# A change to a kernel

A Trainium2 kernel in raw Bass. Each change is traced through the code before it is run; then its result is given, and at the end why.

## The inputs

From the reference program:

~~~python
D_MODEL = 1024
BATCH = 1
SEQ = 256
DEPTH = 2
HEAD_DIM = 64
NSA_HEADS = 8
NSA_KV_HEADS = 2
NSA_GROUP = NSA_HEADS // NSA_KV_HEADS
NSA_WIDTH = NSA_HEADS * HEAD_DIM
KV_WIDTH = NSA_KV_HEADS * HEAD_DIM
CMP_LEN = 32
CMP_STRIDE = 16
CMP_HIDDEN = 2 * HEAD_DIM
SEL_BLOCK = 64
N_SELECT = 16
WINDOW = 512
Q_BLOCK = 128
MASK_VALUE = -1e30
SEL_FORCE = 1e6
CONV_WIDTH = 256
CONV_K = 3
HGRN_HEADS = 4
HGRN_WIDTH = HGRN_HEADS * HEAD_DIM
HGRN_CHUNK = 64
LB_FLOOR = 1e-30
MIX_WIDTH = NSA_WIDTH + CONV_WIDTH + HGRN_WIDTH
ROPE_THETA = 10000.0
MEM_LEN = 256
CROSS_HEADS = 4
CROSS_WIDTH = CROSS_HEADS * HEAD_DIM
N_GROUPS = 4
EXPERTS_PER_GROUP = 8
N_EXPERTS = N_GROUPS * EXPERTS_PER_GROUP
EXPERT_TOP_K = 2
D_EXPERT = 512
RMS_EPS = 1e-6
IN_SIZES = (NSA_WIDTH, KV_WIDTH, KV_WIDTH, KV_WIDTH, KV_WIDTH, KV_WIDTH, KV_WIDTH, NSA_HEADS * 3,
            CONV_WIDTH, CONV_WIDTH, CONV_WIDTH, HGRN_WIDTH, HGRN_WIDTH, HGRN_WIDTH, HGRN_WIDTH)
IN_WIDTH = sum(IN_SIZES)
def setup_inputs(seed: int = 0) -> dict:
    key = jax.random.key(seed)
    ks = jax.random.split(key, 24)
    f32 = jnp.float32
    def nrm(k, shape, scale):
        return jax.random.normal(k, shape, f32) * scale
    def gain(k, shape):
        return 1.0 + 0.1 * jax.random.normal(k, shape, f32)
    D = D_MODEL
    return {
        'x': nrm(ks[0], (BATCH, SEQ, D), 1.0),
        'mem': nrm(ks[1], (BATCH, MEM_LEN, D), 1.0),
        'w_in': nrm(ks[2], (DEPTH, D, IN_WIDTH), D ** -0.5),
        'conv_w': nrm(ks[3], (DEPTH, CONV_K, CONV_WIDTH), CONV_K ** -0.5),
        'cmp_pe': nrm(ks[4], (DEPTH, 2, CMP_LEN, HEAD_DIM), 0.02),
        'cmp_w1': nrm(ks[5], (DEPTH, 2, CMP_LEN * HEAD_DIM, CMP_HIDDEN), (CMP_LEN * HEAD_DIM) ** -0.5),
        'cmp_w2': nrm(ks[6], (DEPTH, 2, CMP_HIDDEN, HEAD_DIM), CMP_HIDDEN ** -0.5),
        'hgrn_lb_logits': nrm(ks[7], (DEPTH, HGRN_WIDTH), 1.0),
        'hgrn_norm': gain(ks[8], (DEPTH, HGRN_WIDTH)),
        'w_out': nrm(ks[9], (DEPTH, MIX_WIDTH, D), MIX_WIDTH ** -0.5),
        'cross_wq': nrm(ks[10], (DEPTH, D, CROSS_WIDTH), D ** -0.5),
        'cross_wkv': nrm(ks[11], (DEPTH, D, 2 * CROSS_WIDTH), D ** -0.5),
        'cross_wo': nrm(ks[12], (DEPTH, CROSS_WIDTH, D), CROSS_WIDTH ** -0.5),
        'router_group_w': nrm(ks[13], (DEPTH, D, N_GROUPS), D ** -0.5),
        'router_group_b': nrm(ks[14], (DEPTH, N_GROUPS), 0.01),
        'router_expert_w': nrm(ks[15], (DEPTH, D, N_EXPERTS), D ** -0.5),
        'router_expert_b': nrm(ks[16], (DEPTH, N_EXPERTS), 0.01),
        'expert_w_gate_up': nrm(ks[17], (DEPTH, N_EXPERTS, D, 2 * D_EXPERT), D ** -0.5),
        'expert_w_down': nrm(ks[18], (DEPTH, N_EXPERTS, D_EXPERT, D), D_EXPERT ** -0.5),
        'norm_mix': gain(ks[19], (DEPTH, D)),
        'norm_cross': gain(ks[20], (DEPTH, D)),
        'norm_mem': gain(ks[21], (DEPTH, D)),
        'norm_ffn': gain(ks[22], (DEPTH, D)),
        'norm_final': gain(ks[23], (D,)),
    }
def setup_inputs(seed=0):
    import zlib
    import numpy as np
    out = dict(_drawn_inputs(seed))
    spreads = {}
    factors = {'cmp_pe': 2.998, 'router_group_b': 4.522}
    for name, (base, spread) in spreads.items():
        noise = np.random.default_rng([zlib.crc32(name.encode()), seed]).standard_normal(out[name].shape)
        drawn = base * np.exp(spread * noise) if base else spread * noise
        out[name] = jnp.asarray(drawn.astype(out[name].dtype))
    for name, factor in factors.items():
        out[name] = (out[name] * factor).astype(out[name].dtype)
    return out
~~~

## The kernel

This version passes the check below. Parts that the changes do not touch are left out, as marked.

~~~python
from contextlib import ExitStack
import concourse.bass as bass
from concourse import mybir
F32 = mybir.dt.float32
BF16 = mybir.dt.bfloat16
U8 = mybir.dt.uint8
I32 = mybir.dt.int32
ALU = mybir.AluOpType
ACT = mybir.ActivationFunctionType
AX = mybir.AxisListType.X
P = 128
D = 1024
EPS = 1e-6
LB_FLOOR = 1e-30
HD = 64
KV = 2
GRP = 4
NCMP = 16
TOP_IDX = 1000.0
SLOTS = 32
BLOCKS = 3
ROWS = BLOCKS * SLOTS
# ... lines 23 to 25 left out
GROUPS = [(br, tt, i, n) for tt, heads in enumerate((((0, 4),), ((0, 2), (2, 2)))) for br in ("sel", "win")
          for i, n in heads]
NN = len(GROUPS)
GROUPS += [("cross", tt, 0, 2) for tt in range(2)]
NG = len(GROUPS)
USES = {
    0: ["xT1", "dg_0", "lv1_0", "lv2_0", "lv4_0", "lv8_0", "cc", "lv16_0", "lv32_0", "ch", "lv64_0", "off_0",
        "wo0", "wo2", "yT0", "cq0", "yT2", "co0", "co2", "zT0", "zT2"],
    1: ["xT2", "dg_1", "lv1_1", "lv2_1", "lv4_1", "cb", "lv8_1", "lv16_1", "hg", "lv32_1", "lv64_1", "off_1", "hi",
        "wo1", "wo3", "yT1", "yT3", "cq1", "co1", "co3", "zT1", "zT3", "pos"],
    2: ["memk", "xT3", "cmph", "vwgl", "cmp_s_0"] + [f"s{n}_0" for n in range(NN)] + ["av"]
       + [f"s{n}_0" for n in range(NN, NG)],
    3: ["xT0", "hf", "ksvs", "cmpo", "cmp_s_1"] + [f"s{n}_1" for n in range(NG)],
    4: ["hq", "hidT", "rk", "cmp_t"] + [f"t{n}_0" for n in range(NG)],
    5: ["ckv", "rq0"] + [f"t{n}_1" for n in range(NN)] + ["hot"] + [f"t{n}_1" for n in range(NN, NG)],
    6: ["q0", "rq1", "o6", "xo0", "rt"],
    7: ["q1", "kw", "o7", "memv", "xo1"],
}
PLACE = {name: (b, n) for b, names in USES.items() for n, name in enumerate(names)}
DVE_STEPS, POOL_STEPS = 162, 23
N_UNITS = 12
W2_AT = 8 * (C_CB - C_KW)
UNIT_COLS = [2048, 4096, 4096, 4096, 4096, W2_AT + 128, 4096, 4096, 2048, 4096, 4096, 4096]
LAST_USE = ["memk", "hq", "ksvs", "q1", "cmph", "cmpo", "cc", "hi", "hg", "wo2", "wo3", "co3"]
# ... lines 50 to 56 left out
def hymba(nc, L, x, mem, w_units, w_gu, w_dn, norm_final,
          params, lb_logits, consts, masks, out):
    T = 256
    DEPTH = L
    E = w_gu.shape[1]
    PAIRS = E // 2
# ... lines 63 to 65 left out
    with ctx:
        def sb(name, shape, dt=F32):
            return ctx.enter_context(nc.sbuf_tensor(name, shape, dt))
        def sem(name):
            return ctx.enter_context(nc.semaphore(name))
        banks = [ctx.enter_context(nc.psum_tensor(f"bank{b}", [P, 512], F32)) for b in range(8)]
        h = sb("h", [P, 2, 1024])
        memT = sb("memT", [P, 8, 256])
# ... lines 74 to 80 stand in the diff
        lbf = sb("lbf", [P, DEPTH, 2])
        oml = sb("oml", [P, DEPTH, 2])
        small = sb("small", [P, 254])
        posv = sb("posv", [P, 2, PAIRS, BLOCKS])
        gates = sb("gates", [P, 2, PAIRS, BLOCKS])
        order_i = sb("order_i", [1, E], I32)
        npass_i = sb("npass_i", [1, 2], I32)
        dense = sb("dense", [P, 3, 4096])
        ring = sb("ring", [P, 3, 4096])
        share = sb("share", [P, 12288])
        rest = sb("rest", [P, 4352])
        ident = cst[:, 0:128]
        perm = cst[:, 128:256]
        tri = cst[:, 256:384]
        ones = cst[:, 384:512]
# ... lines 96 to 100 left out
        cmp_ok = cst[:, 1092:1124].rearrange("p (t c) -> p t c", t=2)
        own_block = cst[:, 1124:1132].rearrange("p (i v) -> p i v", v=2)
        block_step = cst[:, 1132:1132 + BLOCKS]
# ... lines 104 to 109 stand in the diff
        def cut(t, sizes):
            at, views = 0, []
            for n in sizes:
# ... lines 113 to 155 left out
        cmp_hv = sb("cmp_hv", [P, GRP, KV * NCMP])
        kc = sb("kc", [P, NCMP])
        gate = sb("gate", [P, 2, 24])
        cvw = sb("cvw", [P, 6])
        (ssq, rs, hsum, hrs, lbt, cmx, csum, crr) = cut(small[:, 0:92], [2, 2, 8, 8, 24, 16, 16, 16])
# ... lines 161 to 164 left out
        (xg_b, ys_b, sgate, hid, ht_b, pm_b, pg_b, pgt_b) = cut(
            rest[:, :], [8 * ROWS, 1024, 768, 768, 384, 2 * ROWS, 2 * ROWS, 256])
        xg = xg_b.rearrange("p (k s) -> p k s", k=8)
        pm = pm_b.rearrange("p (t e s) -> p t e s", t=2, e=BLOCKS)
        pg = pg_b.rearrange("p (t e s) -> p t e s", t=2, e=BLOCKS)
        pgT = pgt_b[0:ROWS, :]
        ys = ys_b[0:ROWS, :]
# ... lines 172 to 179 stand in the diff
        r_top, r_np = ys_b[:, 558:559], ys_b[:, 559:560]
        r_pos = rtile(560, 32)
        r_gate = rtile(624, 32)
# ... lines 183 to 203 left out
        def ev(name):
            of = name[0:2] if name in LEVELS_Q or name in LEVELS_K else name
            if of not in events:
                events[of] = sem(of)
            return events[of]
# ... lines 209 to 214 left out
        s_setup = sem("inputs_loaded")
# ... lines 216 to 221 left out
        pg_of = [sem(f"gated_onehot_ready_{l}") for l in range(DEPTH)]
# ... lines 223 to 234 left out
        def alone(eng):
            eng.nop(nofuse=True)
# ... lines 237 to 240 left out
        def bank_done(ins, use):
            ins.then_inc(filled[PLACE[use][0]], 1)
# ... lines 243 to 246 left out
        def bank_drained(ins, use):
            ins.then_inc(drained[PLACE[use][0]], 1)
# ... lines 249 to 268 left out
        @block.sync
        def _(sp):
            sp.dma_start(mem_raw, mem.rearrange("(t p) d -> p t d", p=P)).then_inc(s_mem, 16)
# ... lines 272 to 278 stand in the diff
                eloaded, odd_loaded = eloaded_of[l], odd_loaded_of[l]
                def load_unit(u):
                    s = u % 3
# ... lines 282 to 288 left out
                def load_expert(pair, s, odd):
                    e = sp.value_load(order_i[0:1, bass.ds(pair * 2 + s % 2, 1)], min_val=0, max_val=E - 1)
# ... lines 291 to 310 left out
                sp.wait_ge(ev("npass_ready"), l + 1)
# ... lines 312 to 320 left out
                def other_rows(t, odd, it):
                    sp.wait_ge(efilled[2], it)
                    alone(sp)
                    load_expert(t % PAIRS, 3, odd)
                def down(t, odd, it):
                    sp.wait_ge(efilled[4], it * 2 - 1)
                    alone(sp)
                    load_expert(t % PAIRS, 5, odd)
                    sp.wait_ge(efilled[5], it * 2 - 1)
                    alone(sp)
                    load_expert(t % PAIRS, 4, odd)
                for t in range(1, 1 + STEPS_AHEAD):
# ... lines 333 to 335 left out
                    sp.wait_ge(efilled[3], t)
# ... lines 337 to 341 left out
                with sp.Fori(STEPS_AHEAD // 2, npass * (PAIRS // 2) - 1) as i:
                    for step in (1, 2):
# ... lines 344 to 347 left out
                        sp.wait_ge(efilled[3], t)
# ... lines 349 to 354 left out
                sp.wait_ge(efilled[3], it + 1)
# ... lines 356 to 359 left out
            sp.dma_start(out.rearrange("(t p) d -> p t d", p=P), xhat[:, :, :]).then_inc(s_out, 16)
            sp.wait_ge(s_out, 16)
        @block.tensor
        def _(pe):
            def mm(out_ap, lhsT, rhs, start, stop):
                return pe.matmul(out_ap, lhsT=lhsT, rhs=rhs, start=start, stop=stop, skip_group_check=True)
# ... lines 366 to 374 left out
            for l in range(DEPTH):
                efilled, edrained = efilled_of[l], edrained_of[l]
                half_read, small_read = half_read_of[l], small_read_of[l]
                onehot_ready, pg_ready = onehot_of[l], pg_of[l]
                def wait(name):
                    pe.wait_ge(ev(name), nth(name, l))
# ... lines 381 to 383 left out
                def project_T(out_ap, lhsT_of, src, rhs_cols=slice(0, 256)):
                    for k in range(8):
                        ins = mm(out_ap, lhsT_of(k), src[:, k, rhs_cols], k == 0, k == 7)
                    return ins
                def project_N(out_ap, unit, c0, c1, src, tt):
                    for k in range(8):
                        ins = mm(out_ap, src[:, k, tt * P:(tt + 1) * P], unit[:, k, c0:c1], k == 0, k == 7)
                    return ins
                def two_T(use, unit, c0, src):
# ... lines 393 to 396 left out
                    bank_done(ins, use)
                def two_N(use, unit, c0, c1, src):
                    bk = bank_free(pe, l, use)
                    n = c1 - c0
# ... lines 401 to 413 stand in the diff
                        pe.wait_ge(edrained_of[l - 1][b], n_pairs + 2)
                    for b in (2, 3):
# ... lines 416 to 419 left out
                turn("x", "mix", 0)
                turn("x", "mix", 1)
# ... lines 422 to 539 left out
                def turn_probs(n):
                    pe.wait_ge(ev("p_scaled"), l * NG + (n + 1))
# ... lines 542 to 547 left out
                def values(n):
                    wait_drained(pe, l, f"t{n}_0")
                    wait_drained(pe, l, f"t{n}_1")
# ... lines 551 to 705 left out
                bank_done(memory_values(1), "memv")
                settled("cq0")
                scores(NN)
                turn("y", "cross", 1)
                cross_query(1)
                turn_probs(NN)
                settled("cq1", "memv")
                scores(NN + 1)
                bank_free(pe, l, "xo0")
                values(NN)
                cross_out(0)
# ... lines 717 to 738 stand in the diff
                def gather(n, b):
                    if b == 0:
                        pe.wait_ge(onehot_ready, n + 1)
                    pe.wait_ge(edrained[b], n + 1)
                    for d in range(4 * b, 4 * b + 4):
                        for tt in range(2):
                            ins = mm(banks[d // 4][:, (d % 4) * ROWS:(d % 4 + 1) * ROWS], xhat[:, tt, d * P:(d + 1) * P],
# ... lines 746 to 751 stand in the diff
                alone(pe)
                npass = pe.value_load(npass_i[0:1, 0:1], min_val=1, max_val=MAXP)
                def pair(t, odd, slot_of):
                    it = t
                    for b in range(2):
                        pe.wait_ge(edrained[b], t + 2)
                        pe.wait_ge(edrained[2 + b], it * 2 + 1)
                    for half in range(2):
                        for e in range(2):
                            expert_loaded(pe, l, t, odd, half * 2 + e)
                        for k in range(4 * half, 4 * half + 4):
                            for n in range(2):
                                for e in range(2):
                                    at = (2 * n + e) * SLOTS
                                    w = slot_of(half * 2 + e)[:, (k % 4) * 1024 + n * 512:(k % 4) * 1024 + (n + 1) * 512]
                                    ins = mm(banks[2][at:at + SLOTS, 0:512], xg[:, k, e * SLOTS:(e + 1) * SLOTS], w,
                                             k == 0, k == 7)
                        ins.then_inc(small_read if half == 0 else efilled[2], 1)
# ... lines 770 to 774 left out
                        ins.then_inc(half_read if half == 0 else efilled[3], 1)
                    gather(t + 1, 0)
                    pe.wait_ge(pg_ready, it + 1)
                    pe.wait_ge(edrained[7], it * 2 + 1)
# ... lines 779 to 782 left out
                    ins.then_inc(efilled[7], 1)
                    pe.wait_ge(edrained[2], it * 2 + 3)
                    pe.wait_ge(edrained[6], it * 2 + 1)
# ... lines 786 to 788 left out
                    pe.wait_ge(edrained[3], it * 2 + 3)
# ... lines 790 to 792 left out
                    ins.then_inc(efilled[6], 1)
                    gather(t + 1, 1)
                    pe.wait_ge(edrained[6], it * 2 + 2)
                    for b in (4, 5):
                        pe.wait_ge(edrained[b], it * 3 + 1)
# ... lines 798 to 806 left out
                    ins.then_inc(efilled[4], 1)
# ... lines 808 to 813 left out
                    ins.then_inc(efilled[5], 1)
                    pe.wait_ge(edrained[7], it * 2 + 2)
                    for n in range(2):
                        pe.wait_ge(edrained[4 + n], it * 3 + 3)
                    for tt in range(2):
                        for n in range(2):
                            b = (6 if tt == 0 else 4) + n
                            mm(banks[b][:, 0:512], pgT[:, tt * P:(tt + 1) * P], ys[:, n * 512:(n + 1) * 512],
                               True, True).then_inc(efilled[b], 1)
# ... lines 823 to 827 left out
        def _(act):
# ... lines 829 to 835 left out
            act.wait_ge(s_setup, 16 * N_SETUP)
# ... lines 837 to 839 left out
            for l in range(DEPTH):
                efilled, edrained = efilled_of[l], edrained_of[l]
                def wait(name):
                    act.wait_ge(ev(name), nth(name, l))
                def drain(use, pairs):
                    bk = bank_full(act, l, use)
                    for out_ap, part, scale in pairs:
                        ins = copy(out_ap, part(bk), scale)
                    return ins
                def squares(stage, tt):
                    return act.activation(xhat[:, tt, :], h[:, tt, :], ACT.Square, accum_out=ssq[:, tt:tt + 1])
                def scale(stage):
                    act.activation(xhat[:, 0, :], h[:, 0, :], ACT.Identity,
                                   scale=rs[:, 0:1]).then_inc(ev("xhat0_" + stage), 1)
# ... lines 854 to 860 stand in the diff
                    bk = bank_full(act, l, f"{prefix}T{2 * tt + 1}")
                    alone(act)
                    for d in range(4):
                        ins = act.activation(xnT[:, 4 + d, tt * P:(tt + 1) * P], bk[:, d * P:(d + 1) * P],
                                             ACT.Identity, scale=pcol(l, gain + 4 + d, 1))
                    bank_drained(ins, f"{prefix}T{2 * tt + 1}")
                def whole(bk):
                    return bk[:, 0:512]
                act.activation(scratch[:, 33:34], ident[:, 0:1], ACT.Exp)
# ... lines 870 to 875 left out
                bank_drained(drain("memk", [(flat(memk), whole, 1.0)]), "memk")
# ... lines 877 to 881 left out
                bank_drained(act.activation(f_b, whole(bk), ACT.Exp, scale=-1.0), "hf")
                bank_drained(drain("hq", [(q_b, whole, HD ** -0.5)]), "hq")
                bank_drained(drain("ksvs", [(kraw[:, 0, :], lambda b: b[:, 0:256], 1.0),
                                            (vv[:, 0:256], lambda b: b[:, 256:512], 1.0)]), "ksvs")
                bank_drained(drain("q0", [(qraw_b[:, 0:512], whole, 1.0)]), "q0")
                bank_drained(drain("q1", [(qraw_b[:, 512:1024], whole, 1.0)]), "q1")
                bk = bank_full(act, l, "cmph")
                act.activation(cmp_e, bk[:, 0:P], ACT.Exp, scale=-1.0).then_inc(ev("cmp_e"), 1)
# ... lines 890 to 894 left out
                bank_drained(ins, "hidT")
                bank_drained(drain("kw", [(kraw[:, 1, :], lambda b: b[:, 0:256], 1.0)]), "kw")
# ... lines 897 to 899 left out
                bank_drained(act.activation(gate[:, :, :], b3[:, :, P:152], ACT.Exp, scale=-1.0), "vwgl")
                def exps(n):
                    nh = GROUPS[n][3]
                    nk = 512 // nh
                    act.wait_ge(ev("max_ready"), l * NG + (n + 1))
                    for v in range(2):
# ... lines 906 to 912 left out
                        bank_drained(ins, f"s{n}_{v}")
                def keep_pT(n):
                    bank_drained(drain(f"t{n}_0", [(pT_of(n)[:, 0:512], whole, 1.0)]), f"t{n}_0")
                wait("cmp_shifted")
                act.activation(cmpP, cmpP, ACT.Exp,
                               scale=HD ** -0.5).then_inc(ev("cmp_exp"), 1)
                exps(0)
                bank_drained(drain("cb", [(cvb_b, whole, 1.0)]), "cb")
                bank_drained(drain("cmp_t", [(cmpPT, lambda b: b[:, 0:256], 1.0)]), "cmp_t")
                exps(1)
                keep_pT(0)
                bank_drained(drain("cc", [(cvc_b, whole, 1.0)]), "cc")
# ... lines 925 to 928 left out
                bank_drained(copy(hgr_b, whole(bk)), "hg")
                wait("o_tile0")
                copy(mixT[:, 0:2, 0:P], two(banks[6][:, 0:512])[:, :, 0:P]).then_inc(ev("mix0_heads01"), 1)
                exps(3)
                keep_pT(2)
                bank_drained(drain("ch", [(cvh_b, whole, 1.0)]), "ch")
                exps(4)
                keep_pT(3)
                for half in range(2):
                    use = f"off_{half}"
                    ao = A_[2].rearrange("p (c h) t -> p c h t", h=2)[:, :, half, :]
                    bank_drained(drain(use, [(ao, lambda b: two(b[:, 0:256]), 1.0)]), use)
                bank_drained(drain("hi", [(hi_b, whole, 1.0)]), "hi")
# ... lines 942 to 946 left out
                bank_drained(drain("o6", [(mixT[:, 0:2, P:256], lambda b: two(b[:, 0:512])[:, :, P:256], 1.0)]), "o6")
                bk = bank_full(act, l, "hot")
                for c in range(2):
                    ins = act.activation(mixT[:, 6 + c, :], bk[:, c * 256:(c + 1) * 256], ACT.Identity,
                                         scale=pcol(l, HNORM + c, 1))
                bank_drained(ins, "hot")
                def keep_queries(tt):
                    bank_drained(drain(f"cq{tt}", [(cq[:, :, tt * P:(tt + 1) * P], lambda b: two(b[:, 0:256]), 1.0)]),
# ... lines 955 to 957 left out
                turned("y", G_CROSS, 0)
                keep_queries(0)
                bank_drained(drain("memv", [(flat(memv), whole, 1.0)]), "memv")
                turned("y", G_CROSS, 1)
                exps(NN)
                keep_queries(1)
                keep_pT(NN)
                exps(NN + 1)
# ... lines 966 to 974 stand in the diff
                alone(act)
                npass = act.value_load(npass_i[0:1, 0:1], min_val=1, max_val=MAXP)
                with act.Fori(0, npass * PAIRS) as t:
                    it = t
                    act.wait_ge(efilled[2], it + 1)
                    act.activation(sgate[UP, 0:512], banks[2][0:HD, 0:512], ACT.Silu).then_inc(edrained[2], 1)
                    act.wait_ge(efilled[3], it + 1)
                    act.activation(sgate[UP, 512:768], banks[3][0:HD, 0:256], ACT.Silu).then_inc(edrained[3], 1)
                    act.wait_ge(efilled[6], it * 2 + 1)
                    act.activation(ht_b, banks[6][:, 0:384], ACT.Copy).then_inc(edrained[6], 1)
                    act.wait_ge(efilled[4], it * 2 + 1)
                    act.activation(ys[0:HD, 0:512], banks[4][0:HD, 0:512], ACT.Copy).then_inc(edrained[4], 1)
                    act.wait_ge(efilled[5], it * 2 + 1)
# ... lines 988 to 990 left out
                    ins.then_inc(edrained[5], 1)
# ... lines 992 to 997 left out
            act.activation(xhat[:, 0, :], h[:, 0, :], ACT.Identity, scale=rs[:, 0:1]).then_inc(ev("xhat0_final"), 1)
        @block.gpsimd
        def _(pool):
# ... lines 1001 to 1006 left out
            pool.wait_ge(s_setup, 16 * N_SETUP)
# ... lines 1008 to 1011 left out
            for l in range(DEPTH):
                chain = Chain(pool, pool_step, l * POOL_STEPS, POOL_STEPS, apart=True)
                def wait(name):
                    pool.wait_ge(ev(name), nth(name, l))
                    alone(pool)
# ... lines 1017 to 1019 left out
                pool.tensor_copy(cvw[:, :], pcol(l, CONVW, 6)).then_inc(ev("conv_w"), 1)
# ... lines 1021 to 1043 left out
                for L in HALVES[1:] + [128]:
# ... lines 1045 to 1055 left out
                    if L == 4:
                        wait_drained(pool, l, "q0")
                        wait_drained(pool, l, "q1")
                        tt_(qrot, qraw, cos.unsqueeze(1).broadcast_to([P, GRP, 256]), ALU.mult).then_inc(ev("q_cos"), 1)
                    if L == 8:
                        wait_drained(pool, l, "ksvs")
                        wait_drained(pool, l, "kw")
                        tt_(krot, kraw, cos.unsqueeze(1).broadcast_to([P, 2, 256]), ALU.mult).then_inc(ev("k_cos"), 1)
# ... lines 1064 to 1074 left out
                                                 cvw[:, c * 3 + tap:c * 3 + tap + 1], None, ALU.mult)
                    chain.link(ins)
                    chain.link(tt_(cvy_b, cvy_b, cvh_b, ALU.add))
# ... lines 1078 to 1084 stand in the diff
            V = dve
            MUL, ADD, SUB, MAX, MIN, EQ, GT, LT = (ALU.mult, ALU.add, ALU.subtract, ALU.max, ALU.min, ALU.is_equal,
                                                   ALU.is_gt, ALU.is_lt)
            setup = Chain(dve, setup_step, 0, None)
            def bc(ap, *shape):
                return ap.broadcast_to([P, *shape])
            def inverse_root(link, y, squares, scale):
                n = y.shape[1]
                x, t = root_x[:, 0:n], root_t[:, 0:n]
                link(V.tensor_scalar(x, squares, scale, EPS, MUL, ADD))
                link(V.tensor_scalar(t.bitcast(I32), x.bitcast(I32), 1, None, ALU.logical_shift_right))
                link(V.tensor_scalar(y.bitcast(I32), t.bitcast(I32), -1.0, float(0x5F3759DF), MUL, ADD))
                for step in range(3):
                    link(V.tensor_tensor(t, y, y, MUL))
                    link(V.scalar_tensor_tensor(t, t, -0.5, x, MUL, MUL))
                    ins = V.scalar_tensor_tensor(y, t, 1.5, y, ADD, MUL)
# ... lines 1101 to 1105 left out
            setup.link(inverse_root(setup.link, rs, ssq, 1.0 / D))
            for tt in range(2):
                V.tensor_scalar(mem_raw[:, tt, :], mem_raw[:, tt, :], rs[:, tt:tt + 1], None,
                                MUL).then_inc(ev("mem_hat"), 1)
# ... lines 1110 to 1116 stand in the diff
            dve.wait_ge(ev("lb_exp"), 1)
            setup.link(V.tensor_reduce(tot_, oml[:, :, :].rearrange("p l c -> p c l"), AX, ADD))
            setup.link(V.reciprocal(tot_, tot_))
            setup.link(V.tensor_tensor(oml[:, :, :], oml[:, :, :], bc(tot_.unsqueeze(1), DEPTH, 2), MUL))
            setup.link(V.tensor_copy(lbf[:, 0, :], oml[:, 0, :]))
            for j in range(1, DEPTH):
                setup.link(V.tensor_tensor(lbf[:, j, :], lbf[:, j - 1, :], oml[:, j, :], ADD))
            setup.link(V.tensor_copy(run, oml[:, 0, :]))
            setup.link(V.tensor_tensor(lbf[:, :, :], lbf[:, :, :], bc(run.unsqueeze(1), DEPTH, 2), SUB))
            setup.link(V.tensor_scalar(oml[:, :, :], lbf[:, :, :], -1.0, 1.0, MUL, ADD))
            setup.link(V.tensor_scalar(lbf[:, :, :], lbf[:, :, :], LB_FLOOR, None, MAX))
            dve.wait_ge(ev("mem_turned"), 1)
            for j in range(4):
                g = bc(pcol(0, G_MEM + 2 * j, 2).unsqueeze(2), 2, 256)
                ins = V.tensor_tensor(xnT[:, 2 * j:2 * j + 2, :], two(banks[j][:, 0:512]), g, MUL)
            ins.then_inc(ev("memG"), 1)
            for j in range(4):
                V.tensor_copy(flat(memT[:, 2 * j:2 * j + 2, :]), banks[j][:, 0:512]).then_inc(drained[j], 1)
            for j in range(4):
                dve.wait_ge(drained[j], 1)
            dve.wait_ge(ev("masks"), 2)
            V.memset(scratch[:, 24:25], 0.0).then_inc(ev("memT_ready"), 1)
            for l in range(DEPTH):
                efilled, edrained = efilled_of[l], edrained_of[l]
                onehot_ready, pg_ready, stepped = onehot_of[l], pg_of[l], stepped_of[l]
                chain = Chain(dve, dve_step, l * DVE_STEPS, DVE_STEPS)
                link = chain.link
                def wait(name):
                    dve.wait_ge(ev(name), nth(name, l))
                def own(name, ins):
                    ins.then_inc(ev(name), 1)
                    wait(name)
# ... lines 1149 to 1155 stand in the diff
                    bk = bank_full(dve, l, f"{prefix}T{2 * tt}")
                    g = bc(pcol(l, gain, 4).unsqueeze(2), 4, P)
                    bank_drained(V.tensor_tensor(xnT[:, 0:4, tt * P:(tt + 1) * P],
                                                 bk[:, 0:512].rearrange("p (d t) -> p d t", d=4), g, MUL),
                                 f"{prefix}T{2 * tt}")
                def add_out(prefix, stage, tt):
                    for n in range(2):
                        use = f"{prefix}{tt * 2 + n}"
                        bk = bank_full(dve, l, use)
                        hh = h[:, tt, n * 512:(n + 1) * 512]
                        bank_drained(V.tensor_tensor(hh, hh, bk[:, 0:512], ADD), use)
                    for n in range(2):
                        wait_drained(dve, l, f"{prefix}{tt * 2 + n}")
                    done(f"h{tt}_{stage}", 28 + tt)
# ... lines 1170 to 1174 left out
                V.tensor_scalar(xhat[:, 1, :], h[:, 1, :], rs[:, 1:2], None, MUL).then_inc(ev("xhat1_mix"), 1)
# ... lines 1176 to 1197 left out
                def level_mask(name, m):
                    for half in range(2):
                        use = f"{name}_{half}"
                        bk = bank_full(dve, l, use)
                        if m > 0:
                            wait_drained(dve, l, f"{prev_level[name]}_{half}")
                        alone(dve)
                        bank_drained(V.copy_predicated(a01[:, :, half, :], bc(lvmask[:, m, :].unsqueeze(1), 4, P),
                                                       bk[:, 0:512].rearrange("p (n t) -> p n t", n=4)), use)
                prev_level = {"lv1": "dg"} | {f"lv{2 * L}": f"lv{L}" for L in HALVES[:-1]}
                def rotate(use, rot, name, last):
                    bk = bank_full(dve, l, use)
                    s = bc(sin.unsqueeze(1), 2, 256)
                    bank_drained(V.tensor_tensor(two(tmp), two(bk[:, 0:512]), s, MUL), use)
# ... lines 1212 to 1227 left out
                def normalise(n):
                    br, tt, i0, nh = GROUPS[n]
                    for v in range(2):
                        wait_drained(dve, l, f"s{n}_{v}")
# ... lines 1232 to 1238 left out
                    V.tensor_tensor(pp, pp, bc(r.unsqueeze(2), 2 * nh, 512 // nh), MUL).then_inc(ev("p_scaled"), 1)
                def keep_pT(n):
                    bk = bank_full(dve, l, f"t{n}_1")
                    bank_drained(V.tensor_copy(pT_of(n)[:, 512:1024], bk[:, 0:512]), f"t{n}_1")
                wait_drained(dve, l, "hq")
# ... lines 1244 to 1254 left out
                bank_drained(ins, "ckv")
# ... lines 1256 to 1262 left out
                bank_drained(V.memset(scratch[:, 26:27], 0.0), "cmph")
# ... lines 1264 to 1275 left out
                bank_drained(V.tensor_tensor(
# ... lines 1277 to 1284 left out
                for v in range(KV):
# ... lines 1286 to 1288 left out
                    bank_drained(V.tensor_tensor(cp4[:, :, v, :], sc,
# ... lines 1290 to 1308 left out
                V.tensor_tensor(cp, cp, bc(crr.unsqueeze(2), 16, NCMP), MUL).then_inc(ev("cmp_p"), 1)
# ... lines 1310 to 1321 left out
                V.tensor_copy(mixT[:, 2:4, 0:P], two(banks[7][:, 0:512])[:, :, 0:P]).then_inc(ev("mix0_heads23"), 1)
# ... lines 1323 to 1343 left out
                bank_drained(V.tensor_tensor(o_, bk[:, 0:512].rearrange("p (g e) -> p g e", e=HD),
# ... lines 1345 to 1349 left out
                bank_drained(V.tensor_copy(mixT[:, 2:4, P:256], two(bk[:, 0:512])[:, :, P:256]), "o7")
# ... lines 1351 to 1353 left out
                turned("y", G_CROSS, 0)
                norm("cross", 1)
                maxima(NN)
                turned("y", G_CROSS, 1)
                normalise(NN)
                keep_pT(NN)
                maxima(NN + 1)
                bk = bank_full(dve, l, "xo0")
                bank_drained(V.tensor_copy(coT[:, :, 0:P], two(bk[:, 0:256])), "xo0")
# ... lines 1363 to 1378 stand in the diff
                    link(V.tensor_tensor(onehot, onehot, bc(iota.unsqueeze(1), 2, n), MUL))
                    link(V.tensor_reduce(r_min, onehot, AX, MIN))
                    link(V.tensor_tensor(onehot, bc(iota.unsqueeze(1), 2, n), bc(r_min.unsqueeze(2), 2, n), EQ))
                link(V.tensor_reduce(r_mg, lg, AX, MAX))
                first_of_max(r_mg, lg, iota_g, 4, r_g1)
                link(V.tensor_scalar(r_in.rearrange("p t (g e) -> p t g e", g=4), bc(r_g1.unsqueeze(3), 2, 4, 8),
                                     1e30, -1e30, MUL, ADD))
                link(V.tensor_tensor(le, le, r_in, ADD))
                link(V.tensor_reduce(r_e1, le, AX, MAX))
                first_of_max(r_e1, le, iota_e, 32, r_o1)
# ... lines 1389 to 1395 stand in the diff
                link(V.tensor_reduce(r_sg, rexp[:, :, 0:4], AX, ADD))
                link(V.scalar_tensor_tensor(r_t, rexp[:, :, 4], 1.0, r_sg, ADD, MUL))
                link(V.reciprocal(r_e1, r_t))
                link(V.tensor_tensor(r_e2, r_e1, rexp[:, :, 4], MUL))
                link(V.tensor_tensor(r_o1, r_o1, bc(r_e1.unsqueeze(2), 2, 32), MUL))
                link(V.tensor_tensor(r_o2, r_o2, bc(r_e2.unsqueeze(2), 2, 32), MUL))
                link(V.tensor_tensor(r_gate, r_o1, r_o2, ADD))
# ... lines 1403 to 1405 left out
                def onehot(n):
                    return V.tensor_tensor(pm, bc(iota_slot.unsqueeze(1).unsqueeze(1), 2, BLOCKS, SLOTS),
                                           bc(pos_cols[:, :, pair_cols(n)].unsqueeze(3), 2, BLOCKS, SLOTS), EQ)
                def next_ranks(n):
                    at = pos_cols[:, :, pair_cols(n)]
                    return V.tensor_tensor(at, at, bc(block_step.unsqueeze(1), 2, BLOCKS), SUB)
                def even_odd(ap):
                    return ap.rearrange("p (n s) -> p n s", s=2)
                def by_size(out_ap, values, i):
# ... lines 1415 to 1422 stand in the diff
                onehot(0).then_inc(onehot_ready, 1)
                wait_drained(dve, l, "pos")
# ... lines 1425 to 1427 left out
                for w in range(2):
                    V.tensor_copy(r_pick[:, :, w, 1 - w], r_swap)
                    ins = V.tensor_scalar(r_pick[:, :, w, w], r_swap, -1.0, 1.0, MUL, ADD)
# ... lines 1431 to 1434 left out
                link(V.tensor_scalar(r_two[:, :, 0], r_two[:, :, 0], 0.5, None, MUL))
                link(V.tensor_reduce(r_top, r_two.rearrange("p n w -> p (n w)"), AX, MAX))
# ... lines 1437 to 1442 stand in the diff
                for tt in range(2):
                    link(by_size(gates[:, tt, :, 0:2], r_gate[:, tt, :], tt))
                V.tensor_scalar(posv[:, :, :, 2], posv[:, :, :, 0], -float(SLOTS), None, ADD)
                link(V.tensor_copy(gates[:, :, :, 2], gates[:, :, :, 0]))
                next_ranks(0).then_inc(stepped, 1)
# ... lines 1448 to 1460 stand in the diff
                    V.tensor_tensor(pg, pm, bc(gate_cols[:, :, pair_cols(t % PAIRS)].unsqueeze(3), 2, BLOCKS, SLOTS),
                                    MUL).then_inc(pg_ready, 1)
# ... lines 1463 to 1467 left out
                    for b, c0, c1 in ((2, 0, 512), (3, 512, 768)):
                        dve.wait_ge(edrained[b], it * 2 + 2)
                        V.tensor_tensor(hid[UP, c0:c1], sgate[UP, c0:c1], banks[b][UP, 0:c1 - c0],
                                        MUL).then_inc(edrained[b], 1)
                    gathered(t + 1)
                    dve.wait_ge(efilled[7], it * 2 + 1)
                    V.tensor_copy(pgT, banks[7][0:ROWS, 0:256]).then_inc(edrained[7], 1)
                    dve.wait_ge(efilled[4], it * 2 + 1)
                    V.tensor_copy(ys[0:HD, 512:1024], banks[4][UP, 0:512]).then_inc(edrained[4], 1)
                    dve.wait_ge(efilled[5], it * 2 + 1)
# ... lines 1478 to 1480 left out
                    ins.then_inc(edrained[5], 1)
                    for tt in range(2):
                        for n in range(2):
                            b = (6 if tt == 0 else 4) + n
                            dve.wait_ge(efilled[b], it * 2 + 2)
                            hh = h[:, tt, n * 512:(n + 1) * 512]
                            V.tensor_tensor(hh, hh, banks[b][:, 0:512], ADD).then_inc(edrained[b], 1)
                    for b in (4, 5):
                        dve.wait_ge(edrained[b], it * 3 + 4)
                    for b in (6, 7):
                        dve.wait_ge(edrained[b], it * 2 + 3)
# ... lines 1492 to 1494 left out
            inverse_root(setup.link, rs, ssq, 1.0 / D).then_inc(ev("rstd_final"), 1)
# ... lines 1496 to 1501 left out
def constants():
# ... lines 1503 to 1505 left out
    inv = (10000.0 ** (-np.arange(half, dtype=np.float32) / half)).astype(np.float32)
    ang = (np.arange(256, dtype=np.float32)[None, :] * inv[p % half][:, None]).astype(np.float32)
    sign = np.where(p % HD < half, -1.0, 1.0)[:, None]
    eye = np.eye(P, dtype=np.float32)
    tok = np.arange(2)[None, :, None] * P + p[:, None, None]
    blk = np.arange(NCMP)[None, None, :]
    ok = ((blk * 16 + 31 <= tok) & (blk < NCMP - 1)).astype(np.float32)
    rows = np.arange(P) // NCMP
    own = np.zeros((P, GRP, KV), np.float32)
    own[p, rows // KV, rows % KV] = 1.0
    f = np.concatenate([
        eye, eye[p ^ half], (p[:, None] < p[None, :]).astype(np.float32), np.ones((P, P), np.float32),
        np.cos(ang), np.sin(ang) * sign,
        np.broadcast_to(np.arange(SLOTS, dtype=np.float32), (P, SLOTS)),
        np.broadcast_to(np.arange(4) - TOP_IDX, (P, 4)), np.broadcast_to(np.arange(32) - TOP_IDX, (P, 32)),
# ... lines 1521 to 1527 stand in the diff
def kernel(**inputs):
    import numpy as _np
# ... lines 1530 to 1534 left out
    def cols(w):
        n = w.shape[1] // P
        return _np.moveaxis(w.reshape(L, n, P, -1), 1, 2).reshape(L, P, -1)
    def rows(w):
        return _np.broadcast_to(w[:, None, :], (L, P, w.shape[-1]))
    conv = _np.moveaxis(a["conv_w"].reshape(L, 3, 2, P), 3, 1).transpose(0, 1, 3, 2).reshape(L, P, 6)
    pe = a["cmp_pe"].reshape(L, 2, 16, 2, HD).transpose(0, 3, 4, 1, 2).reshape(L, P, 32)
    router = _np.concatenate([a["router_group_w"], a["router_expert_w"]], axis=2)
# ... lines 1543 to 1564 left out
    E = a["expert_w_gate_up"].shape[1]
    w_gu = a["expert_w_gate_up"].reshape(L, E, 2, 4, P, 1024).transpose(0, 1, 2, 4, 3, 5).reshape(L, E, 2, P, 4096)
    w_dn = a["expert_w_down"].reshape(L, E, 4, P, 1024).transpose(0, 1, 3, 2, 4).reshape(L, E, P, 4096)
    f, masks = constants()
# ... lines 1569 to 1583 left out
~~~

## The check

Each version is built for the chip and then run in the instruction-level simulator with its race detector on. The run must end, and the outputs must be finite and agree with the reference within bounds. A version can fail by a data race, a semaphore race, a deadlock, NaN or inf, wrong values, a read of memory that it has not written, or a refusal by the build. The simulator fills memory that was never written with NaN and refuses most reads of bytes that still belong to an earlier tile.

## Change 1, to the kernel above

~~~diff
--- before.py
+++ after.py
@@ -74,7 +74,8 @@
         xnT = sb("xnT", [P, 8, 256])
         xhat = sb("xhat", [P, 2, 1024])
         cst = sb("cst", [P, consts.shape[1]])
-        cbf = sb("cbf", [P, 288], BF16)
+        cbf = sb("cbf", [P, 544], BF16)
+        chosen_b = sb("chosen_b", [P, 2, 32], BF16)
         lvmask = sb("lvmask", [P, 8, 128], U8)
         par = sb("par", [P, DEPTH, NPAR])
         lb_in = sb("lb_in", [P, DEPTH, 2])
@@ -104,6 +105,8 @@
         ident_b = cbf[:, 0:128]
         causal_b = cbf[:, 128:256]
         cmp_no_b = cbf[:, 256:288].rearrange("p (t c) -> p t c", t=2)
+        tri_b = cbf[:, 288:416]
+        ones_b = cbf[:, 416:544]
         def pcol(l, a, n):
             return par[:, l, a:a + n]
         G_MIX, G_CROSS, G_MEM, G_FFN, CONVW, PE_C, HNORM, RBIAS, RW = 0, 8, 16, 24, 32, 38, 70, 72, 108
@@ -172,8 +175,8 @@
         UP = slice(HD, P)
         def rtile(at, n):
             return ys_b[:, at:at + 2 * n].rearrange("p (t c) -> p t c", t=2)
-        rl, rlog, r_in, r_o1, r_o2, chosen = [
-            rtile(a, n) for a, n in ((0, 36), (72, 36), (144, 32), (272, 32), (336, 32), (400, 32))]
+        rl, rlog, r_in, r_o1, r_o2 = [
+            rtile(a, n) for a, n in ((0, 36), (72, 36), (144, 32), (272, 32), (336, 32))]
         rexp = rtile(464, 36)
         r_g1 = rtile(536, 4)
         r_mg, r_sg, r_e1, r_e2, r_t, r_min = [ys_b[:, 544 + 2 * i:546 + 2 * i] for i in range(6)]
@@ -272,7 +275,7 @@
             sp.dma_start(cst[:, :], consts).then_inc(s_consts, 16)
             sp.dma_start(par[:, :, :], params.rearrange("l p n -> p l n")).then_inc(s_setup, 16)
             sp.dma_start(h[:, :, :], x.rearrange("(t p) d -> p t d", p=P)).then_inc(s_setup, 16)
-            sp.dma_start(rest[:, 0:1312], masks).then_inc(s_setup, 16)
+            sp.dma_start(rest[:, 0:1568], masks).then_inc(s_setup, 16)
             sp.dma_start(lb_in[:, :, :], lb_logits).then_inc(s_setup, 16)
             for l in range(DEPTH):
                 efilled, half_read, small_read = efilled_of[l], half_read_of[l], small_read_of[l]
@@ -401,13 +404,13 @@
                     for tt in range(2):
                         ins = project_N(bk[:, tt * n:(tt + 1) * n], unit, c0, c1, src, tt)
                     bank_done(ins, use)
-                def turn(prefix, stage, tt):
-                    wait(f"xhat{tt}_{stage}")
+                def turn(prefix, stage, tt, rows=xhat):
+                    wait(f"xhat{tt}_{stage}" if rows is xhat else f"h{tt}_{stage}")
                     for j in range(2):
                         bk = bank_free(pe, l, f"{prefix}T{tt * 2 + j}")
                         for d in range(4):
                             k = 4 * j + d
-                            ins = pe.transpose(bk[:, d * P:(d + 1) * P], xhat[:, tt, k * P:(k + 1) * P], ident)
+                            ins = pe.transpose(bk[:, d * P:(d + 1) * P], rows[:, tt, k * P:(k + 1) * P], ident)
                         bank_done(ins, f"{prefix}T{tt * 2 + j}")
                 if l:
                     for b in (0, 1):
@@ -717,22 +720,25 @@
                 turn_probs(NN + 1)
                 bank_free(pe, l, "xo1")
                 values(NN + 1)
+                turn("z", "ffn", 0, h)
                 cross_out(1)
                 bk = bank_free(pe, l, "rt")
-                for tt in range(2):
-                    turn("z", "ffn", tt)
+                def route(tt):
                     settled(f"zT{2 * tt}", f"zT{2 * tt + 1}")
                     for k in range(8):
                         ins = mm(bk[:, tt * 36:(tt + 1) * 36], xnT[:, k, tt * P:(tt + 1) * P],
                                  pcol(l, RW + k * 36, 36), k == 0, k == 7)
-                bank_done(ins, "rt")
+                    return ins
+                route(0)
+                turn("z", "ffn", 1, h)
+                bank_done(route(1), "rt")
                 wait("chosen")
                 bk = bank_free(pe, l, "pos")
-                mm(bk[:, 0:E], tri, chosen[:, 0, :], True, True)
-                mm(bk[:, E:2 * E], ones, chosen[:, 0, :], True, False)
-                mm(bk[:, E:2 * E], tri, chosen[:, 1, :], False, True)
-                mm(bk[:, 2 * E:3 * E], ones, chosen[:, 0, :], True, False)
-                ins = mm(bk[:, 2 * E:3 * E], ones, chosen[:, 1, :], False, True)
+                mm(bk[:, 0:E], tri_b, chosen_b[:, 0, :], True, True)
+                mm(bk[:, E:2 * E], ones_b, chosen_b[:, 0, :], True, False)
+                mm(bk[:, E:2 * E], tri_b, chosen_b[:, 1, :], False, True)
+                mm(bk[:, 2 * E:3 * E], ones_b, chosen_b[:, 0, :], True, False)
+                ins = mm(bk[:, 2 * E:3 * E], ones_b, chosen_b[:, 1, :], False, True)
                 bank_done(ins, "pos")
                 for b in range(8):
                     wait_drained(pe, l, USES[b][-1])
@@ -746,6 +752,8 @@
                                      pm[:, tt, :, :].rearrange("p e s -> p (e s)"), tt == 0, tt == 1)
                         if d % 4 == 3:
                             ins.then_inc(efilled[d // 4], 1)
+                wait("xhat0_ffn")
+                wait("xhat1_ffn")
                 gather(0, 0)
                 gather(0, 1)
                 wait("npass_ready")
@@ -854,7 +862,7 @@
                 def norm(stage, tt):
                     wait(f"h{tt}_{stage}")
                     squares(stage, tt).then_inc(ev(f"squares{tt}_{stage}"), 1)
-                    if tt == 0:
+                    if tt == 0 and stage != "ffn":
                         wait("rstd0_" + stage)
                         scale(stage)
                 def turned(prefix, gain, tt):
@@ -966,9 +974,13 @@
                 keep_pT(NN + 1)
                 bank_drained(drain("xo1", [(coT[:, :, P:256], lambda b: two(b[:, 0:256]), 1.0)]), "xo1")
                 norm("ffn", 0)
+                turned("z", G_FFN, 0)
                 norm("ffn", 1)
-                turned("z", G_FFN, 0)
                 turned("z", G_FFN, 1)
+                for tt in range(2):
+                    wait(f"rstd{tt}_ffn")
+                    act.activation(xhat[:, tt, :], h[:, tt, :], ACT.Identity,
+                                   scale=rs[:, tt:tt + 1]).then_inc(ev(f"xhat{tt}_ffn"), 1)
                 wait("route_in")
                 act.activation(rexp[:, :, 0:5], rlog[:, :, 0:5], ACT.Exp).then_inc(ev("route_exp"), 1)
                 wait("npass_ready")
@@ -1078,7 +1090,8 @@
                 tt_(flat(mixT[:, 4:6, :]), cvy_b, cvb_b, ALU.mult).then_inc(ev("conv_done"), 1)
                 chain.close()
                 if l + 1 < DEPTH:
-                    wait("npass_ready")
+                    pool.wait_ge(pg_of[l], 2)
+                    alone(pool)
                     gained(xnT[:, :, :], l + 1).then_inc(ev("memG"), 1)
         @block.vector
         def _(dve):
@@ -1110,7 +1123,7 @@
             dve.wait_ge(s_consts, 16)
             dve.wait_ge(s_setup, 16 * N_SETUP)
             V.tensor_copy(lvmask[:, :, :], mask_in).then_inc(ev("masks"), 1)
-            V.tensor_copy(cbf[:, :], rest[:, 1024:1312]).then_inc(ev("masks"), 1)
+            V.tensor_copy(cbf[:, :], rest[:, 1024:1568]).then_inc(ev("masks"), 1)
             mx, tot_, run = lbt[:, 0:2], lbt[:, 2:4], lbt[:, 4:6]
             setup.link(V.tensor_reduce(mx, lb_in[:, :, :].rearrange("p l c -> p c l"), AX, MAX))
             V.tensor_tensor(lbf[:, :, :], lb_in[:, :, :], bc(mx.unsqueeze(1), DEPTH, 2), SUB).then_inc(ev("lb_in"), 1)
@@ -1149,7 +1162,7 @@
                 def norm(stage, tt):
                     wait(f"squares{tt}_{stage}")
                     own(f"rstd{tt}_{stage}", inverse_root(link, rs[:, tt:tt + 1], ssq[:, tt:tt + 1], 1.0 / D))
-                    if tt == 1:
+                    if tt == 1 and stage != "ffn":
                         V.tensor_scalar(xhat[:, 1, :], h[:, 1, :], rs[:, 1:2], None,
                                         MUL).then_inc(ev("xhat1_" + stage), 1)
                 def turned(prefix, gain, tt):
@@ -1363,16 +1376,18 @@
                 normalise(NN + 1)
                 add_out("co", "ffn", 0)
                 keep_pT(NN + 1)
+                turned("z", G_FFN, 0)
                 norm("ffn", 0)
                 add_out("co", "ffn", 1)
-                turned("z", G_FFN, 0)
+                turned("z", G_FFN, 1)
                 norm("ffn", 1)
-                turned("z", G_FFN, 1)
                 bk = bank_full(dve, l, "rt")
                 lg = rl[:, :, 0:4]
                 le = rl[:, :, 4:36]
-                bank_drained(V.tensor_tensor(rl, bk[:, 0:72].rearrange("p (t c) -> p t c", t=2),
-                                             bc(pcol(l, RBIAS, 36).unsqueeze(1), 2, 36), ADD), "rt")
+                for tt in range(2):
+                    ins = V.scalar_tensor_tensor(rl[:, tt, :], bk[:, tt * 36:(tt + 1) * 36], rs[:, tt:tt + 1],
+                                                 pcol(l, RBIAS, 36), MUL, ADD)
+                bank_drained(ins, "rt")
                 wait_drained(dve, l, "rt")
                 def first_of_max(best, vals, iota, n, onehot):
                     link(V.tensor_tensor(onehot, vals, bc(best.unsqueeze(2), 2, n), EQ))
@@ -1389,7 +1404,7 @@
                 link(V.scalar_tensor_tensor(r_in, r_o1, -1e30, le, MUL, ADD))
                 link(V.tensor_reduce(r_e2, r_in, AX, MAX))
                 first_of_max(r_e2, r_in, iota_e, 32, r_o2)
-                own("chosen", V.tensor_tensor(chosen, r_o1, r_o2, ADD))
+                V.tensor_tensor(chosen_b[:, :, :], r_o1, r_o2, ADD).then_inc(ev("chosen"), 1)
                 V.tensor_tensor(rlog[:, :, 0:4], lg, bc(r_mg.unsqueeze(2), 2, 4), SUB)
                 V.tensor_tensor(rlog[:, :, 4], r_e2, r_e1, SUB).then_inc(ev("route_in"), 1)
                 wait("route_exp")
@@ -1415,8 +1430,9 @@
                     link(V.tensor_tensor(r_prod[i], bc(even_odd(values).unsqueeze(2), PAIRS, 2, 2), r_pick, MUL))
                     return V.tensor_reduce(out_ap, r_prod[i], AX, ADD)
                 bk = bank_full(dve, l, "pos")
+                wait("chosen")
                 link(V.scalar_tensor_tensor(r_pos, bk[:, 0:2 * E].rearrange("p (t e) -> p t e", t=2), 1.0,
-                                            chosen, ADD, MUL))
+                                            chosen_b[:, :, :], ADD, MUL))
                 bank_drained(V.tensor_copy(r_cnt, bk[:, 2 * E:3 * E]), "pos")
                 V.tensor_scalar(posv[:, :, 0, 0:2], r_pos[:, :, 0:2], -1.0, None, ADD)
                 link(V.tensor_scalar(posv[:, :, 0, 2], r_pos[:, :, 0], -1.0 - SLOTS, None, ADD))
@@ -1437,6 +1453,13 @@
                 link(V.tensor_scalar(r_steps, iota_slot[:, 0:MAXP], float(SLOTS), r_top, MUL, LT))
                 link(V.tensor_reduce(r_np, r_steps, AX, ADD))
                 own("npass_ready", V.tensor_copy(npass_i[0:1, 0:1], r_np[0:1, :]))
+                def gathered(n):
+                    for b in range(2):
+                        dve.wait_ge(efilled[b], n + 1)
+                        g = bc(pcol(l, G_FFN + 4 * b, 4).unsqueeze(2), 4, ROWS)
+                        V.tensor_tensor(xg[:, 4 * b:4 * b + 4, :], banks[b][:, 0:4 * ROWS].rearrange("p (d s) -> p d s", d=4),
+                                        g, MUL).then_inc(edrained[b], 1)
+                gathered(0)
                 link(V.tensor_scalar(r_pos, r_pos, -1.0, None, ADD))
                 for tt in range(2):
                     link(by_size(posv[:, tt, :, 0:2], r_pos[:, tt, :], tt))
@@ -1448,13 +1471,6 @@
                 chain.close()
                 alone(dve)
                 npass = dve.value_load(npass_i[0:1, 0:1], min_val=1, max_val=MAXP)
-                def gathered(n):
-                    for b in range(2):
-                        dve.wait_ge(efilled[b], n + 1)
-                        g = bc(pcol(l, G_FFN + 4 * b, 4).unsqueeze(2), 4, ROWS)
-                        V.tensor_tensor(xg[:, 4 * b:4 * b + 4, :], banks[b][:, 0:4 * ROWS].rearrange("p (d s) -> p d s", d=4),
-                                        g, MUL).then_inc(edrained[b], 1)
-                gathered(0)
                 with dve.Fori(0, npass * PAIRS) as t:
                     it = t
                     dve.wait_ge(onehot_ready, t + 1)
@@ -1521,7 +1537,8 @@
         ok.reshape(P, 32), own.reshape(P, 8),
         np.broadcast_to(np.array([2 * SLOTS, SLOTS, 2 * SLOTS]), (P, BLOCKS))], axis=1).astype(np.float32)
     bf = np.concatenate([
-        eye, np.where(p[None, :] > p[:, None], -1e30, 0.0), (1.0 - ok.reshape(P, 32)) * -1e30], axis=1)
+        eye, np.where(p[None, :] > p[:, None], -1e30, 0.0), (1.0 - ok.reshape(P, 32)) * -1e30,
+        (p[:, None] < p[None, :]), np.ones((P, P))], axis=1)
     s, t = p[:, None], p[None, :]
     masks = [s == t] + [(s // (2 * L) == t // (2 * L)) & (s % (2 * L) < L) & (t % (2 * L) >= L) for L in HALVES]
     return f, np.concatenate([np.stack(masks, 1).reshape(P, -1), bf], axis=1).astype(np.float32)
~~~

### Trace

1. The diff, in order.
 - `cbf` grows from 288 to 544 bf16 columns; a new `chosen_b` [P,2,32] in bf16.
 - `tri_b` = `cbf[:, 288:416]`, `ones_b` = `cbf[:, 416:544]`.
 - `chosen` leaves `ys_b`.
 - The mask load becomes `rest[:, 0:1568]`.
 - `turn` gains `rows`; with `h` it waits on `h{tt}_{stage}`.
 - PE tail: `turn("z", "ffn", 0, h)` moves before `cross_out(1)`; routing is split into `route(0)`, `turn` 1, `route(1)`; the pos matmuls read bf16.
 - PE waits on `xhat0_ffn` and `xhat1_ffn` before `gather(0, 0)`.
 - ACT: no early scale for ffn; both xhat tiles are written after `turned`.
 - Pool: `memG` gating changes to `pg_of[l]` >= 2.
 - DVE: the mask copy widens, `xhat1_ffn` is dropped, `turned`/`norm` are reordered, logits are scaled by `rs`, `chosen_b` is written, `gathered(0)` moves earlier.
 - `constants` appends two [128,128] blocks. `USES` is not in the diff.

2. Does the constant block have matching widths? Masks take 8*128 = 1024 columns. `bf` was 128+128+32 = 288 and becomes 288+128+128 = 544. The total is 1568, equal to the load and to `rest[:, 1024:1568]`. `rest` has 4352 columns. The first new block is `p[:, None] < p[None, :]`, the same as `tri`. The values 0 and 1 are exact in bf16. `V.tensor_copy(cbf[:, :], rest[:, 1024:1568])` writes them before use, so widths and contents match.

3. Who writes `chosen_b` before its reads? DVE writes it and increments `chosen`; PE has `wait("chosen")`; DVE has a new `wait("chosen")` before the `scalar_tensor_tensor` that reads it. Sums are accumulated in fp32 PSUM, and counts up to 256 are exact. This one is ordered.

4. Is the logit algebra right? PE transposes raw `h`, the drains multiply by `G_FFN`, and the matmul gives the sum of h*g*w. DVE computes `bk * rs[:, tt] + bias`. The token is the partition of the logits, so `rs[:, tt:tt+1]` is the right scalar. That equals the old normalised logits up to rounding. `rs` of tile 1 is ordered by `own`, and tile 0 earlier. No wrong value is visible here.

5. Are xhat tiles ready for the gather? ACT writes each with `then_inc(ev(f"xhat{tt}_ffn"), 1)` after waiting `rstd{tt}_ffn`. PE waits on both before `gather(0, 0)`. ACT's own `squares` also write xhat; it is the same engine, and `squares` are followed by a DVE handshake (`squares{tt}` to `rstd{tt}`) that ACT waits for. Closed by those waits.

6. Can the moved turn obtain its bank? `turn("z", "ffn", 0, h)` first waits `h0_ffn`, then runs `bank_free(pe, l, "zT0")`. Then `cross_out(1)` follows on the same queue.
 `PLACE` is `{name: (b, n) for b, names in USES.items() for n, name in enumerate(names)}`. Bank 0's list numbered: xT1 0, dg_0 1, lv1_0 2, lv2_0 3, lv4_0 4, lv8_0 5, cc 6, lv16_0 7, lv32_0 8, ch 9, lv64_0 10, off_0 11, wo0 12, wo2 13, yT0 14, cq0 15, yT2 16, co0 17, co2 18, zT0 19, zT2 20. Bank 1 ends cq1, co1, co3, zT1, zT3, pos.
 So co2 precedes zT0 in bank 0, and co3 precedes zT1 in bank 1.

7. Who fills co2? DVE drains it in `add_out("co", "ffn", 1)` through `use = f"{prefix}{tt * 2 + n}"`, giving co2 and co3 for tile 1. The fill is `cross_out(1)`, whose input is the second half of `coT`, drained from "xo1" after `values(NN + 1)`. The body of `cross_out` is left out, but co2 and co3 are the tile 1 outputs and `cross_out(0)` comes before tile 1's `coT` half exists. Before the change the order was `cross_out(0)`, `cross_out(1)`, z turns, which fits the list co0, co2, zT0, zT2.

8. Numbers for l = 0. Setup increments `drained[0]` once (`V.tensor_copy(flat(memT...)).then_inc(drained[j], 1)`). After co0 is drained, uses 0 to 17 give 18 more, so `drained[0]` = 19. Being free for use number 19 means that 19 uses plus the setup drain are done, which is 20. The twentieth increment is co2's drain.
 The body of `bank_free` is left out. Its role is fixed by the printed counterparts: one shared counter per bank, `bank_done` incrementing `filled[PLACE[use][0]]`, `bank_drained` incrementing `drained[...]`, and the use index n stored in `PLACE`. A counter of this kind cannot let zT0 pass ahead of co2 with n = 19.

9. Follow the engines. PE: after `values(NN + 1)`, `h0_ffn` arrives once DVE has added co0 and co1. PE then stands at `drained[0]` for 20 and has not issued `cross_out(1)`. DVE: `add_out("co", "ffn", 0)` ends, `keep_pT(NN + 1)` runs, then `turned("z", G_FFN, 0)` does `bank_full(dve, l, "zT0")`, waiting for a fill PE never gives. Even if it passed, co2's drain stands behind it in `add_out("co", "ffn", 1)`. ACT: xo1 is drained, `norm("ffn", 0)` needs only `h0_ffn`, then `turned("z", G_FFN, 0)` waits for zT1's fill. All three stand. Could another drain of bank 0 supply the missing count? Each `bank_drained` belongs to one listed use, and all earlier uses are already counted; the expert loop uses separate `edrained` semaphores. Nothing supplies it.

10. Is an alternative reading possible, with zT0 filled first under the old index? DVE's own order is now also zT0 before co2, so both sides were moved, yet the list keeps co2 at 18 and zT0 at 19. `bank_full` for zT0 would then want the fill counted after co2's, so the consumer waits as well. The cycle holds from the consumer side too.

11. Remaining places. `gathered(0)` now precedes `link` ops on `ys_b` and writes `xg`; PE's `gather(0, *)` waits for `npass_ready` only after itself, so that order is sound. Pool's `pg_of[l]` >= 2 wait needs two trips, and `npass * PAIRS` supplies at least PAIRS. `xnT` reads by `route` precede the one-hots. Growth is 512 + 128 bytes per partition; the full total cannot be formed from the printed lines.

12. Weighing: the constants, bf16 operands, scaling and xhat order hold. The moved turn asks for bank 0 use 19 while use 18 is still to be issued behind it on PE. This does not depend on the schedule and strikes in layer 0, before any output. The forecast is a hang among PE, DVE and ACT; the only reserve is the unprinted body of `bank_free`.

Verdict before the run: it deadlocks (chance of passing: 4 in 100).

### Result

The version deadlocked.

~~~text
DeadlockException: Deadlock detected!
simulate(): machine quiescent with 33 timeline(s) still parked — deadlock:
  core 0 I-2657: parked on SemWait { wait: SyncWait { sync_type: semaphore, id: 108, ant_name: Some("bank0_drained"), wait_mode: sem_ge_imm, wait_value: Some(20), wait_reg: None }, receive_overhead_ns: 29 }
  core 0 I-4727: parked on SemWait { wait: SyncWait { sync_type: semaphore, id: 101, ant_name: Some("bank1_filled"), wait_mode: sem_ge_imm, wait_value: Some(21), wait_reg: None }, receive_overhead_ns: 4 }
  core 0 I-5165: parked on SemWait { wait: SyncWait { sync_type: semaphore, id: 186, ant_name: Some("gated_onehot_ready_0"), wait_mode: sem_ge_imm, wait_value: Some(2), wait_reg: None }, receive_overhead_ns: 8 }
  core 0 I-5798: parked on SemWait { wait: SyncWait { sync_type: semaphore, id: 100, ant_name: Some("bank0_filled"), wait_mode: sem_ge_imm, wait_value: Some(20), wait_reg: None }, receive_overhead_ns: 7 }
[cut]
~~~

## Trying a fix

Steps 6 to 9 found this. The `bank0_drained` wait for 20 is zT0's at index 19, and `bank0_filled` 20 and `bank1_filled` 21 await zT0 and zT1, because `USES` still lists co2 and co3 first. The table must follow the moved `turn`, in both banks.

~~~diff
--- before.py
+++ after.py
@@ -31,7 +31,7 @@
 USES = {
     0: ["xT1", "dg_0", "lv1_0", "lv2_0", "lv4_0", "lv8_0", "cc", "lv16_0", "lv32_0", "ch", "lv64_0", "off_0",
-        "wo0", "wo2", "yT0", "cq0", "yT2", "co0", "co2", "zT0", "zT2"],
+        "wo0", "wo2", "yT0", "cq0", "yT2", "co0", "zT0", "co2", "zT2"],
     1: ["xT2", "dg_1", "lv1_1", "lv2_1", "lv4_1", "cb", "lv8_1", "lv16_1", "hg", "lv32_1", "lv64_1", "off_1", "hi",
-        "wo1", "wo3", "yT1", "yT3", "cq1", "co1", "co3", "zT1", "zT3", "pos"],
+        "wo1", "wo3", "yT1", "yT3", "cq1", "co1", "zT1", "co3", "zT3", "pos"],
     2: ["memk", "xT3", "cmph", "vwgl", "cmp_s_0"] + [f"s{n}_0" for n in range(NN)] + ["av"]
        + [f"s{n}_0" for n in range(NN, NG)],
~~~

zT0 now needs only co0's drain and zT1 only co1's. DVE drains zT0 and ACT drains zT1 before co2 and co3 are wanted, which matches the order on PE. List lengths and last names stay, so other counts hold. The remaining risk is a fault the hang hid: the wider mask load, the earlier `gathered(0)`, or left-out lines that alias `rest` or count on the old order. That risk looks modest. Chance of passing: 85 in 100.

The patched version passed the check.

The pass confirms that moving `zT0` and `zT1` ahead of `co2` and `co3` in `USES` cures the deadlock; the patched version was not run on a chip. All of change 1 stays. `co2` and `co3` share banks with the turn and now wait for its drains. Moving only `turn("z", "ffn", 0, h)` back behind `cross_out(1)` would not mend it, even with the old table: DVE would still stand in `turned("z", G_FFN, 0)`, waiting for the fill of `zT0`, before it reaches `add_out("co", "ffn", 1)`, which drains `co2`. Going back to the old order would take moving that `turned` call on DVE behind `add_out("co", "ffn", 1)` as well, and would undo the early turn. Neither line of the table was tested alone.

## Why change 1 failed

`PLACE` numbers each bank's uses by their position in `USES`, so the list has to give the order in which PE issues them and in which they are drained. Before the change PE issued `cross_out(1)` ahead of the ffn turns, as the list says, so the drain that each turn awaited had its fill already issued.

A chip would hang too: the waits cannot be met, and the Trainium skill's page on debugging hangs names an unsatisfiable set of semaphore waits as a usual cause (not run).

The trace in hindsight. The forecast was right. Steps 6 to 9 decided it, and step 9 also placed ACT on `zT1`. Steps 7 and 8 rested on the left-out bodies of `cross_out` and `bank_free`; the printed wait of 20 settles the doubt about `bank_free`. The failing run stopped before the expert loop, so it does not test steps 3, 5 and 11; the patched version keeps those lines and passed.

To carry over. When a use of a shared PSUM bank is moved ahead of another on the issuing engine, recount the per-bank use list that supplies its semaphore values, and check that the drain it awaits is not fed from behind it on the same queue and that the draining engines take the uses in an order that fits.
